# A change to a kernel

A Trainium2 kernel in raw Bass. Each change is traced through the code before it is run; then its result is given, and at the end why.

## The inputs

From the reference program:

~~~python
D_MODEL = 1024
BATCH = 1
SEQ = 256
DEPTH = 1
N_HEADS_ATTN = 8
HEAD_DIM = 64
ATTN_WIDTH = N_HEADS_ATTN * HEAD_DIM
IDX_HEADS = 8
IDX_DIM = 32
TOPK_MAX = 256
Q_BLOCK = 128
CONV_WIDTH = D_MODEL - ATTN_WIDTH
CONV_GROUPS = 8
CONV_K = 3
MIX_WIDTH = ATTN_WIDTH + CONV_WIDTH
ROPE_THETA = 500000.0
ROPE_DIM = HEAD_DIM // 4
D_FF = ((-(-8 * D_MODEL // 3)) + 255) // 256 * 256
DEEPNORM_ALPHA = (2.0 * DEPTH) ** 0.25
DEEPNORM_BETA = (8.0 * DEPTH) ** -0.25
EPS = 1e-5
NEG_INF = -1e30
IN_SPLITS = (ATTN_WIDTH, HEAD_DIM, HEAD_DIM, IDX_HEADS * IDX_DIM, IDX_DIM, IDX_HEADS,
             CONV_WIDTH, CONV_WIDTH, CONV_WIDTH)
IN_COLS = sum(IN_SPLITS)
DEPTH_2 = 2
N_MIXERS = 4
N_PER_MIXER = tuple((DEPTH_2 - m + N_MIXERS - 1) // N_MIXERS for m in range(N_MIXERS))
PLE_DIM = 256
ROPE_THETA_2 = 10000.0
EPS_2 = 1e-6
D_FF_2 = (-((-8 * D_MODEL) // 3) + 255) // 256 * 256
GLA_HEADS = 4
GLA_DK = D_MODEL // 2
GLA_DV = D_MODEL
GLA_HK = GLA_DK // GLA_HEADS
def setup_inputs(seed=0):
    out = dict(first_inputs(seed))
    for name, value in second_inputs(seed + 1).items():
        if name != "x":
            out[name + "_2"] = value
    return out
def setup_inputs(seed=0):
    import zlib
    import numpy as np
    out = dict(_drawn_inputs(seed))
    spreads = {}
    factors = {'ple_norm_2': 5.684,
     'gla_b_gate_f_2': 8.0,
     'gla_b_gate_b_2': 8.0,
     'diff_g_q_2': 3.644,
     'diff_g_k_2': 3.703,
     'diff_lam_q1_2': 2.864,
     'diff_lam_k1_2': 5.567,
     'diff_lam_k2_2': 6.176,
     'diff_g_sub_2': 2.796}
    for name, (base, spread) in spreads.items():
        noise = np.random.default_rng([zlib.crc32(name.encode()), seed]).standard_normal(out[name].shape)
        drawn = base * np.exp(spread * noise) if base else spread * noise
        out[name] = jnp.asarray(drawn.astype(out[name].dtype))
    for name, factor in factors.items():
        out[name] = (out[name] * factor).astype(out[name].dtype)
    return out
~~~

## The kernel

This version passes the check below. Parts that the changes do not touch are left out, as marked.

~~~python
from contextlib import ExitStack
import numpy as np
import concourse.bass as bass
from concourse import mybir
F32 = mybir.dt.float32
F32R = mybir.dt.float32r
ALU = mybir.AluOpType
ACT = mybir.ActivationFunctionType
AX = mybir.AxisListType.X
P = 128
T = 256
D = 1024
KT = D // P
# ... lines 14 to 16 left out
HD = 64
# ... lines 18 to 32 left out
ROWS_A = [("b_ada", 48), ("ln1_g", 8), ("ln1_b", 8), ("ln2_g", 8), ("ln2_b", 8),
          ("attn_norm_g", 4), ("conv_norm_g", 4), ("conv_w", 12)]
ROWS_B = [("norm_mix_2", 16), ("norm_ffn_2", 16), ("ple_norm_2", 16), ("gla_b_gate_f_2", 4),
# ... lines 36 to 38 left out
    at, n = {}, 0
    for name, k in rows:
        at[name] = n
        n += k
    return at, n
COL_A, NA = column_of(ROWS_A)
COL_B, NB = column_of(ROWS_B)
CONSTS = [("ident", P), ("blk", P), ("rot_q", P), ("rot_i", P), ("rot_d", P), ("cos_q", T), ("sin_q", T),
          ("cos_i", T), ("sin_i", T), ("cos_d", T), ("sin_d", T), ("causal", 3 * P), ("gla_mask", 2 * P)]
COL_C, NC = column_of(CONSTS)
def shape_constants():
# ... lines 50 to 104 left out
        ph.s0, ph.j0, ph.tile0, ph.used0 = len(slabs), used["split"] // 4, tile, used[ph.by]
        if ph.slot is None:
            ph.slot = 1 - slot
        ph.landed, ph.free = [], []
# ... lines 109 to 119 left out
        ph.next = next((q for q in phases[n + 1:] if q.split), None) if ph.ahead else None
    return phases
PHASES = plan()
PH = {ph.name: ph for ph in PHASES}
# ... lines 124 to 149 left out
class Steps:
    def __init__(self, eng, own):
        self.eng, self.own, self.n = eng, own, {}
    def seen(self, sem, k=1):
        self.n[sem.name] = self.n.get(sem.name, 0) + k
    def next(self, sem, k=1):
        self.seen(sem, k)
        self.eng.wait_ge(sem, self.n[sem.name])
    def again(self, sem=None, less=0):
        sem = sem or self.own
        wait(self.eng, sem, self.n.get(sem.name, 0) - less)
    def did(self, ins, sem=None):
        sem = sem or self.own
        self.seen(sem)
        ins.then_inc(sem, 1)
    def link(self, ins, sem=None):
        self.did(ins, sem)
        self.again(sem)
class Banks:
# ... lines 169 to 173 left out
    def claim(self, b, sem):
        self.settle(b)
        self.n[sem.name] = self.n.get(sem.name, 0) + 1
        self.last[b.name] = (sem, self.n[sem.name])
        return self.n[sem.name]
# ... lines 179 to 181 left out
def build(nc, a, out, stop=None):
    ctx = ExitStack()
    with ctx:
# ... lines 185 to 199 left out
        const = sb("const", NC)
        ones = sb("ones", P)
        cols_a, cols_b = sb("cols_a", NA), sb("cols_b", NB)
        mod = sb("mod", 48)
        fold = sb("fold", 48)
        c_act = sb("c_act", 8)
# ... lines 206 to 215 left out
        res = sb("res", KT * T)
        om = sb("om", KT * T)
        ohi, olo = sb("ohi", KT * T, F32R), sb("olo", KT * T, F32R)
# ... lines 219 to 221 left out
        rstd = sb("rstd", T + 2)
        work = sb("work", 2048)
        acthi, actlo = sb("acthi", FT * T, F32R), sb("actlo", FT * T, F32R)
        U = place["acthi"]
        xin, pin = sb("xin", 2048, at=place["work"]), sb("pin", 1024, at=U)
        rows_a, rows_b, rows_c = (sb(f"rows_{n}", P, at=U + 1024 + P * i) for i, n in enumerate("abc"))
        early = [sb(f"early{i}", SLAB, at=U + 1408 + SLAB * i) for i in range(2)]
        sq, pp = sb("sq", 2048, at=U), sb("pp", 2048, at=U + 4096)
# ... lines 230 to 253 left out
        O = place["om"]
# ... lines 255 to 262 left out
        d_t1, d_t2 = sb("d_t1", 512, at=U + 10240), sb("d_t2", 512, at=U + 10752)
        d_nsq = sb("d_nsq", 2048, at=U)
        o_tok = sb("o_tok", 2048, at=O)
        G = [ctx.enter_context(nc.psum_tensor(f"gemm{i}", [P, 512], F32)) for i in range(4)]
        X = [ctx.enter_context(nc.psum_tensor(f"aux{i}", [P, 512], F32)) for i in range(4)]
        def sem(name):
# ... lines 269 to 274 stand in the diff
        hi_ready, lo_ready = sem("hi_ready"), sem("lo_ready")
        scaled_by_c, pool_summed, dve_summed = sem("scaled_by_c"), sem("pool_summed"), sem("dve_summed")
        z_done = sem("z_done")
        tile_done = sem("tile_done")
        dve_read = sem("dve_read")
        act_step, dve_step, pool_step = sem("act_step"), sem("dve_step"), sem("pool_step")
        setup_t, c_ready_t, c_ready, p_in = sem("setup_t"), sem("c_ready_t"), sem("c_ready"), sem("p_in")
        lam_sum, lam_exp = sem("lam_sum"), sem("lam_exp")
        om_ready, ohi_ready, olo_ready = sem("om_ready"), sem("ohi_ready"), sem("olo_ready")
        sq_ready, stat_done, sd_ready = sem("sq_ready"), sem("stat_done"), sem("sd_ready")
        squares_summed = sem("squares_summed")
        mean_done, mean_ready, centered, normed, res_ready = (
            sem("mean_done"), sem("mean_ready"), sem("centered"), sem("normed"), sem("res_ready"))
# ... lines 288 to 313 left out
        def C(name, n=P):
            return const[:, COL_C[name]:COL_C[name] + n]
        def A(name, t=0, n=1):
            return cols_a[:, COL_A[name] + t:COL_A[name] + t + n]
        def B(name, t=0, n=1):
            return cols_b[:, COL_B[name] + t:COL_B[name] + t + n]
        def tl(buf, t, n=1, w=T):
            if isinstance(t, int):
                return buf[:, t * w:(t + n) * w]
            return buf[:, bass.ds(t * w, n * w)]
        def bc(ap, n):
            w = ap.shape[1]
            return ap.rearrange("p (r n) -> p r n", r=1).to_broadcast([P, n, w])
        def v3(ap, n):
            return ap.rearrange("p (r n) -> p r n", r=n)
# ... lines 329 to 366 left out
        sources = {
# ... lines 368 to 371 left out
            "gate_up0": gate_up(a["w_gate"][0], 0, a["w_up"][0], 0), "down0": down(a["w_down"][0]),
            "gla_z": z_slab,
            "gla_q": columns(gla_in, 0), "gla_k": columns(gla_in, 512), "gla_v": columns(gla_in, 1024),
# ... lines 375 to 384 left out
        def on(name):
            return stop is None or PH[name].s0 < PH[stop].s0
# ... lines 387 to 401 left out
        def _(sp):
            sp.dma_start(rows_c[0:KT, :], a["c"][0].rearrange("(r n) -> r n", n=P)).then_inc(c_in, 16)
            sp.dma_start(ident, a["shape_constants"][:, 0:P]).then_inc(c_in, 16)
            for ph in PHASES:
# ... lines 406 to 409 left out
                if not ph.ring:
                    i = int(ph.name[3:]) - 2
                    for dst, src in sources[ph.name](0, early[i]):
                        sp.dma_start(dst, src).then_inc(early_in[i], 16)
                    continue
                def load(at, ph=ph):
                    slot = (ph.slot + at.parity) % 2
                    if ph.free[0 if at.it is not None else at.i] is not None:
                        by = {f[0] for f in (ph.free[1:] if at.it is not None else [ph.free[at.i]])}
                        assert len(by) == 1
                        done = reader_done[by.pop()]
                        sp.wait_ge(done, at.of([f[1] if f else 0 for f in ph.free]))
                    for dst, src in sources[ph.name](at.i, slot):
# ... lines 423 to 428 stand in the diff
                    sp.wait_ge(out_read, 2 * (tt + 1))
                    sp.dma_start(out[0, tt * P:(tt + 1) * P, :], tl(o_tok, tt, w=D)).then_inc(stored, 16)
                sp.wait_ge(stored, 16 * TT)
        @block.gpsimd
        def _(pool):
# ... lines 434 to 437 left out
            def rope_cosines(r):
                src, tiles, cos = ((2, (0, 1), "cos_q"), (4, (2, 3), "cos_q"), (8, (4, 7), None), (8, (5, 6), "cos_i"))[r]
                pool.wait_ge(rope_src, src)
                if r == 0:
                    pool.wait_ge(const_in, 16)
                if cos:
                    me.did(pool.tensor_tensor(v3(tl(rope_out, tiles[0], 2), 2), v3(tl(rope_in, tiles[0], 2), 2),
                                              bc(C(cos, T), 2), ALU.mult), rope_cos)
# ... lines 446 to 451 stand in the diff
            POOL_ROPES = {4: (2, 3)}
            def sum_slab(i):
                ph = PH[f"ada{i}"]
                w = raw[ph.slot]
                me.next(scaled_by_c)
                me.link(pool.tensor_tensor(w[:, 0:2048], w[:, 0:2048], w[:, 2048:4096], ALU.add))
                me.link(pool.tensor_tensor(w[:, 0:1024], w[:, 0:1024], w[:, 1024:2048], ALU.add))
                wait(pool, mod_done, half_free(i))
                pool.wait_ge(olo_ready, KT)
                me.did(pool.tensor_tensor(tl(macc, mod_half(i), w=512), w[:, 0:512], w[:, 512:1024], ALU.add), pool_summed)
            for i in POOL_SLABS:
                ph = PH[f"ada{i}"]
                if on(ph.name):
                    by, count = ph.free[0]
# ... lines 466 to 472 left out
            def ffn(k):
                ph = PH[f"gate_up{k}"]
                n0 = FT * k
                def body(at):
                    for j in range(2):
# ... lines 478 to 483 left out
                        if not (isinstance(t, int) and t == 0):
                            wait(pool, acthi_ready, n)
                            pool.tensor_tensor(tl(actlo, t - 1), tl(prod, 1 - j), tl(acthi, t - 1).bitcast(F32),
                                               ALU.subtract).then_inc(actlo_ready, 1)
                rounds(pool, ph, body)
                wait(pool, acthi_ready, n0 + FT)
                pool.tensor_tensor(tl(actlo, FT - 1), tl(prod, 1), tl(acthi, FT - 1).bitcast(F32),
                                   ALU.subtract).then_inc(actlo_ready, 1)
            SQ_BEFORE = {"gla_z": 4 + 4 + 4, "gate_up1": GH, "gate_up2": 4}
            def skip_squares(name):
                me.seen(sq_ready, SQ_BEFORE[name])
            def sum_squares():
                me.next(sq_ready, 2)
                me.did(pool.tensor_tensor(sq_sum[:, :], tl(sq, 0), tl(sq, 1), ALU.add))
                for t in range(2, KT):
                    me.next(sq_ready)
                    me.again()
                    ins = pool.tensor_tensor(sq_sum[:, :], sq_sum[:, :], tl(sq, t), ALU.add)
                    me.did(ins) if t < KT - 1 else me.did(ins, squares_summed)
            def ple(k):
                for t in range(KT):
                    me.next(ple_sig)
                    if t == 0:
                        me.next(pp_ready, KT)
# ... lines 508 to 516 stand in the diff
                for d in range(2):
                    me.link(pool.memset(seg[d][:, :], 1.0))
                    edge = 0 if d == 0 else CH - 1
                    me.did(pool.memset(v3(seg[d][:, :], 16)[:, :, edge:edge + 1], 0.0), seg_ready)
            if on("gla_r"):
                for d in range(2):
# ... lines 523 to 538 left out
            if on("diff_v"):
                for r in range(8):
# ... lines 541 to 544 left out
                    me.did(pool.tensor_tensor(v3(d_t1[:, :], 2), v3(tl(buf, t, 2), 2), bc(C("cos_d", T), 2),
                                              ALU.mult), qk_cos)
            if on("gate_up2"):
                skip_squares("gate_up2")
                sum_squares()
                ffn(2)
            if on("ple_proj2"):
                sum_squares()
                ple(2)
# ... lines 554 to 564 stand in the diff
                    ap = a[name]
                    flat_ap = ap.rearrange(" ".join("abc"[:len(ap.shape)]) + " -> (" + " ".join("abc"[:len(ap.shape)]) + ")")
                    act.dma_start(rows[n:n + k, :], flat_ap.rearrange("(r n) -> r n", n=P)).then_inc(params_in, 16)
                    n += k
            for n, name in enumerate(("diff_lam_q1_2", "diff_lam_k1_2", "diff_lam_q2_2", "diff_lam_k2_2")):
# ... lines 570 to 575 stand in the diff
                if q == 0:
                    act.wait_ge(landed[slot], at.of(ph.landed))
                act.activation(whi[hslot][:, q * w:(q + 1) * w], raw[slot][:, q * w:(q + 1) * w],
                               ACT.Copy).then_inc(hi_ready, 1)
            def ahead(ph, at, q):
                nxt = follow(ph, at)
                if nxt is None or not on(nxt[0].name):
                    return
                if q == 0:
                    wait(act, tile_done, at.lin(ph.tile0, ph.tiles))
                split(*nxt, q)
            def prep(order=range(KT), free=None, squares=False, then=None):
                if free:
                    wait(act, tile_done, free)
                for t in order:
                    me.next(om_ready)
                    me.did(act.activation(tl(ohi, t), tl(om, t), ACT.Copy), ohi_ready)
                    if then:
                        then(t)
                    if squares:
                        me.did(act.activation(tl(sq, t), tl(res, t), ACT.Square), sq_ready)
            def root(bank, n, scale, e, dst, done=stat_done, ready=sd_ready):
                me.next(done)
                me.link(act.activation(dst, bank[:, 0:n], ACT.Ln, bias=eps[:, e:e + 1], scale=scale))
                me.did(act.activation(dst, dst, ACT.Exp, scale=-0.5), ready)
            def roots(pairs, scale, e, done=stat_done, ready=sd_ready):
                for bank, dst in pairs:
                    me.next(done)
                    me.did(act.activation(dst, bank[:, :], ACT.Ln, bias=eps[:, e:e + 1], scale=scale))
                me.again()
                for bank, dst in pairs:
                    me.did(act.activation(dst, dst, ACT.Exp, scale=-0.5), ready)
            def group_root(groups, src, buf, scale, e, banks, then=None):
                for n, g in enumerate(groups):
                    me.next(mixed_ready, 2)
                    me.did(act.activation(tl(buf, 2 * g, 2), tl(src, 2 * g, 2), ACT.Square), sq_ready)
                if then:
                    then()
                roots([(banks[n], tl(buf, 2 * g, 2)) for n, g in enumerate(groups)], scale, e)
            act.wait_ge(set_zero, 3)
# ... lines 616 to 622 stand in the diff
                def one(ph, at, t):
                    wait(act, tile_done, at.lin(ph.tile0 + t + 1, ph.tiles))
                    bank, n = bank_of(ph, at, t)
                    kw = {"scale": scale_of(t)} if scale_of else {}
                    me.did(act.activation(dst_of(at, t), bank[:, 0:n], ACT.Copy, **kw), sem_)
                return one
            def gemm(name, one=None, after=None):
                if not on(name):
                    return
                ph = PH[name]
                def body(at):
                    for t in range(ph.tiles):
                        for q in quarters(ph, t):
                            ahead(ph, at, q)
                        if one:
                            one(ph, at, t)
                        if after:
                            after(at, t)
                rounds(act, ph, body)
            def scale_by_c(i):
                ph = PH[f"ada{i}"]
                act.wait_ge(side_in, 16 * (POOL_SLABS.index(i) + 1))
                for k in range(KT):
                    w = raw[ph.slot][:, 512 * k:512 * (k + 1)]
                    ins = act.activation(w, w, ACT.Copy, scale=c_act[:, k:k + 1])
                me.did(ins, scaled_by_c)
            gemm("in_q", evac(lambda at, t: tl(rope_in, t), rope_src))
# ... lines 650 to 666 left out
            if on("ada11"):
                group_root((2, 3), mixed, mix_sq, 1.0 / HD, 0, X[0:2])
                prep(order=(4, 5, 6, 7), free=PH["in_gb"].tile0 + 4)
                scale_by_c(7)
                for i in range(NH + 1):
                    if i < NH:
                        me.next(max_ready)
                        for qt, (c0, n) in enumerate(((0, P), (P, 2 * P))):
                            ap = logit[:, 384 * (i % 2) + c0:384 * (i % 2) + c0 + n]
                            ins = act.activation(ap, ap, ACT.Exp, bias=neg_max[:, 2 * (i % 2) + qt:2 * (i % 2) + qt + 1],
                                                 accum_out=sums[:, 2 * (i % 2) + qt:2 * (i % 2) + qt + 1])
                        me.did(ins, exp_done)
                    if i >= 1:
# ... lines 680 to 682 left out
                        me.did(act.activation(tl(prob_t, (i - 1) % 2, w=384), G[2 + (i - 1) % 2][:, 0:384],
                                              ACT.Copy), pt_ready)
            if on("out0"):
                group_root((0, 1), mixed, mix_sq, 1.0 / HD, 0, X[0:2],
                           lambda: [split(PH["out0"], At(0), q) for q in range(4)])
                prep(order=(0, 1, 2, 3))
            gemm("out0")
            def layer_norm(n, squares):
                for t in range(0, KT, 2):
                    me.next(centered)
# ... lines 693 to 702 stand in the diff
                n0 = FT * k
                def high(n, t, j):
                    wait(act, prod_done, n + 1)
                    act.activation(tl(acthi, t), tl(prod, j), ACT.Copy).then_inc(acthi_ready, 1)
                def after(at, t):
                    if t % 2 == 0:
# ... lines 709 to 713 left out
                    act.activation(tl(sg, j), tl(gt, j), ACT.Silu).then_inc(silu_done, 1)
                    if not (isinstance(m, int) and m == 0):
                        high(n - 1, m - 1, 1 - j)
                gemm(f"gate_up{k}", after=after)
# ... lines 718 to 722 left out
            if on("gla_z"):
                layer_norm(1, True)
                root(X[0], T + 2, 1.0 / D, 1, rstd[:, :])
            gemm("gla_q")
            gemm("gla_k")
            if on("gla_v"):
                for d in range(2):
                    act.wait_ge(la_read, 2 * d + 2)
                    me.link(act.activation(g_b[d][:, :], g_la[d][:, :], ACT.Abs))
                    me.link(act.activation(g_b[d][:, :], g_b[d][:, :], ACT.Exp, scale=-1.0))
                    me.did(act.activation(g_b[d][:, :], g_b[d][:, :], ACT.Ln, bias=ones[:, 0:1]), lg_ready)
            def v_dst(buf):
                return lambda at, t: buf[:, t * D + at.i * 512:t * D + at.i * 512 + 512]
            v_scale = lambda t: rstd[:, T + t:T + t + 1]
            if on("gla_v"):
                act.wait_ge(z_ready, 1)
            ph = PH["gla_v"]
            v_evac = evac(v_dst(g_v), v_ready, v_scale)
            def gla_after(at, t):
                if at.i == 1 and t == 0:
                    for d in range(2):
                        me.next(b_ready)
                        me.did(act.activation(g_la[d][:, :], g_b[d][:, :], ACT.Exp, scale=1.0 / TAU), grow_ready)
                        me.did(act.activation(g_ke[d][:, :], g_b[d][:, :], ACT.Exp, scale=-1.0 / TAU), grow_ready)
                if at.i == 1 and t == 1:
                    for d in range(2):
                        me.next(dist_ready)
                        me.did(act.activation(g_b[d][:, :], g_b[d][:, :], ACT.Exp, scale=1.0 / TAU), fall_ready)
# ... lines 751 to 768 left out
            def ple(k):
# ... lines 770 to 774 left out
                def after(at, t):
# ... lines 776 to 786 left out
            for base, name in ((0, "diff_q"), (4, "diff_k")):
                def after(at, t, base=base):
# ... lines 789 to 802 left out
            if on("out2"):
                for i in range(NH + 1):
                    if i < NH:
                        me.next(max_ready)
                        for c in range(2):
                            for qt in range(2):
# ... lines 809 to 811 left out
                                ins = act.activation(tl(d_p, 4 * (i % 2) + 2 * c + qt),
                                                     G[2 * (i % 2) + c][:, qt * T:(qt + 1) * T], ACT.Exp,
                                                     bias=neg_max[:, n:n + 1], scale=HD ** -0.5,
# ... lines 815 to 829 left out
        def _(dve):
            me = Steps(dve, dve_step)
            def low(ph, at, q):
# ... lines 833 to 835 left out
                dve.tensor_tensor(wlo[hslot][:, q * w:(q + 1) * w], raw[slot][:, q * w:(q + 1) * w],
                                  whi[hslot][:, q * w:(q + 1) * w].bitcast(F32), ALU.subtract).then_inc(lo_ready, 1)
            def gemm(name, one=None, after=None):
                if not on(name):
                    return
                ph = PH[name]
                def body(at):
                    for t in range(ph.tiles):
                        nxt = follow(ph, at)
                        if nxt is not None and on(nxt[0].name):
                            for q in quarters(ph, t):
                                low(*nxt, q)
                        if one:
                            wait(dve, tile_done, at.lin(ph.tile0 + t + 1, ph.tiles))
                            one(at, t, bank_of(ph, at, t)[0])
                        if after:
                            after(at, t)
                rounds(dve, ph, body)
            def prep(make, order=range(KT), free=None):
                if free:
                    wait(dve, tile_done, free)
                def rest(t):
                    me.next(ohi_ready)
                    me.did(dve.tensor_tensor(tl(olo, t), tl(om, t), tl(ohi, t).bitcast(F32), ALU.subtract), olo_ready)
                last = None
                for t in order:
                    me.did(make(t), om_ready)
                    if last is not None:
                        rest(last)
                    last = t
                rest(last)
            def modulate(i):
                ph = PH[f"ada{i}"]
                if ph.ring:
                    src, came = raw[ph.slot], (landed[ph.slot], ph.landed[0])
                else:
                    src, came = early[i - 2], (early_in[i - 2], 16)
# ... lines 873 to 875 left out
                me.link(dve.tensor_scalar(acc, src[:, 0:512], c_act[:, 0:1], None, ALU.mult))
                for k in range(1, KT - 1):
                    me.link(dve.scalar_tensor_tensor(acc, src[:, 512 * k:512 * (k + 1)], c_act[:, k:k + 1], acc,
                                                     ALU.mult, ALU.add))
                k = KT - 1
                me.did(dve.scalar_tensor_tensor(acc, src[:, 512 * k:512 * (k + 1)], c_act[:, k:k + 1], acc,
                                                ALU.mult, ALU.add), dve_summed)
            dve.wait_ge(set_zero, 3)
# ... lines 884 to 906 stand in the diff
                bank = G[2 + layer]
                me.link(dve.tensor_copy(tl(p_hi, layer, w=512), bank[:, :]))
                me.did(dve.tensor_tensor(tl(p_lo, layer, w=512), bank[:, :], tl(p_hi, layer, w=512).bitcast(F32),
                                         ALU.subtract), dve_read)
            me.did(dve.memset(v3(upad[:, :], 4)[:, :, 0:2], 0.0))
            lam4 = lam_in[:, :].rearrange("p (e s n) -> p e s n", e=2, s=2)
            me.link(dve.tensor_tensor(lam4[:, :, 0, :], lam4[:, :, 0, :], lam4[:, :, 1, :], ALU.mult))
            me.did(dve.tensor_reduce(lam[:, 0:2], lam4[:, :, 0, :], AX, ALU.add), lam_sum)
            me.next(lam_exp)
            me.link(dve.tensor_tensor(lam[:, 4:5], lam[:, 3:4], lam[:, 2:3], ALU.subtract))
            me.link(dve.tensor_scalar(lam[:, 4:5], lam[:, 4:5], -LAMBDA_INIT, None, ALU.add))
            me.did(dve.tensor_scalar(lam[:, 5:6], B("diff_g_sub_2"), 1.0 - LAMBDA_INIT, None, ALU.mult))
            def rope(r):
# ... lines 920 to 925 left out
                else:
                    t = (0, 2, None, 5)[r]
                    me.did(dve.tensor_tensor(v3(tl(mixed, t, 2), 2), v3(bank[:, :], 2),
                                             bc(C("sin_i" if r == 3 else "sin_q", T), 2), ALU.mult), rot_read)
                    pairs = ((t, 2),)
                me.next(rope_cos)
                me.again(rot_read)
                for t, n in pairs:
                    ins = dve.tensor_tensor(tl(rope_out, t, n), tl(rope_out, t, n), tl(mixed, t, n), ALU.add)
                me.did(ins, roped)
            gemm("in_q")
# ... lines 937 to 941 left out
            if on("in_gc"):
# ... lines 943 to 945 left out
                me.link(dve.tensor_scalar(v3(vtok[:, :], 2)[:, :, 64:72], v3(vtok[:, :], 2)[:, :, 64:72],
# ... lines 947 to 986 left out
            def group_make(src, buf, gain):
                def make(t):
                    if t % 2 == 0:
                        me.next(sd_ready)
                    return dve.scalar_tensor_tensor(tl(om, t), tl(src, t), gain(t), tl(buf, t), ALU.mult, ALU.mult)
                return make
            if on("ada11"):
# ... lines 994 to 997 left out
                for i in range(NH + 2):
# ... lines 999 to 1011 left out
                    if 1 <= i <= NH:
                        me.next(exp_done)
                        s = (i - 1) % 2
                        me.link(dve.reciprocal(rsum[:, 2 * s:2 * s + 2], sums[:, 2 * s:2 * s + 2]))
# ... lines 1016 to 1023 left out
                me.link(dve.tensor_tensor(mod[:, 16:48], X[3][:, 16:48], A("b_ada", 16, 32), ALU.add), mod_read)
                me.link(dve.tensor_scalar(mod[:, 32:40], mod[:, 32:40], 1.0, None, ALU.add))
                me.did(dve.tensor_tensor(fold[:, 0:8], A("ln1_g", 0, 8), mod[:, 32:40], ALU.mult))
                me.link(dve.tensor_tensor(fold[:, 8:16], A("ln1_b", 0, 8), mod[:, 32:40], ALU.mult))
                me.did(dve.tensor_tensor(fold[:, 8:16], fold[:, 8:16], mod[:, 24:32], ALU.add))
# ... lines 1029 to 1031 left out
                me.link(dve.tensor_tensor(fold[:, 40:48], A("ln2_b", 0, 8), B("norm_mix_2", 0, 8), ALU.mult))
            if on("out0"):
                for q in range(4):
                    low(PH["out0"], At(0), q)
                me.again(mixed_ready)
                prep(mix_make, order=(0, 1, 2, 3))
            def residual(gate=None):
                def one(at, t, bank):
                    m = at.lin(t, PH_tiles[0])
                    if gate is None:
                        ins = dve.tensor_tensor(tl(res, m), bank[:, 0:T], tl(res, m), ALU.add)
                    else:
                        g = mod[:, gate + m:gate + m + 1] if isinstance(m, int) else mod[:, bass.ds(m + gate, 1)]
                        ins = dve.scalar_tensor_tensor(tl(res, m), bank[:, 0:T], g, tl(res, m), ALU.mult, ALU.add)
                    ins.then_inc(dve_read, 1)
                return one
            PH_tiles = [4]
            def add_to_residual(name, gate=None):
                PH_tiles[0] = PH[name].tiles
                gemm(name, residual(gate))
                if on(name):
                    me.seen(dve_read, PH[name].tiles * PH[name].n)
            add_to_residual("out0", 16)
            def layer_norm(n):
                me.again(dve_read)
                me.next(mean_done)
                me.link(dve.tensor_scalar(mean[:, :], X[0][:, 0:T], 1.0 / D, None, ALU.mult), mean_ready)
                for t in range(0, KT, 2):
                    me.did(dve.tensor_tensor(v3(tl(res, t, 2), 2), v3(tl(res, t, 2), 2), bc(mean[:, :], 2),
# ... lines 1061 to 1073 stand in the diff
                me.again(dve_read)
                me.again(ple_added)
                prep(lambda t: dve.tensor_scalar(tl(om, t), tl(res, t), gain(t), None, ALU.mult), free=free)
            def ffn(k):
                if not on(f"gate_up{k}"):
                    return
                n0 = FT * k
                def one(at, t, bank):
# ... lines 1082 to 1087 left out
                    else:
                        ins = dve.tensor_tensor(dst, bank[:, 0:T], rstd[:, 0:T], ALU.mult)
                    ins.then_inc(gate_in if t % 2 == 0 else up_in, 1)
                gemm(f"gate_up{k}", one)
                if k == 0:
                    dve.wait_ge(res_ready, KT)
                add_to_residual(f"down{k}", 40 if k == 0 else None)
            def ple(k):
                if not on(f"ple_proj{k}"):
                    return
                rms(lambda t: B("ple_norm_2", KT * (k - 1) + t), PH[f"gate_up{k}"].tile0 + 4 * PH[f"gate_up{k}"].n)
                gemm(f"ple_proj{k}")
                root()
                def add(t):
                    me.next(ple_prod)
                    me.did(dve.tensor_tensor(tl(res, t), tl(res, t), tl(prod, t % 2), ALU.add), ple_added)
                def one(at, t, bank):
                    m = 4 * at.i + t
                    wait(dve, ple_sig, KT * (k - 1) + m - 1)
                    me.did(dve.tensor_tensor(tl(gt, t % 2), bank[:, 0:T], rstd[:, 0:T], ALU.mult), ple_in)
                    if m:
                        add(m - 1)
                gemm(f"ple_gate{k}", one)
                add(KT - 1)
# ... lines 1112 to 1114 left out
            if on("gla_z"):
# ... lines 1116 to 1118 left out
                for o in (0, 32):
                    ins = dve.tensor_tensor(g_z[o:o + RANK, :], X[1][o:o + RANK, 0:T], rstd[o:o + RANK, 0:T], ALU.mult)
# ... lines 1121 to 1168 left out
            if on("out1"):
# ... lines 1170 to 1195 left out
                def make(t):
                    if t % 4 == 0:
                        me.next(sd_ready)
                    if t % 2 == 0:
                        me.next(gated)
                    return dve.scalar_tensor_tensor(tl(om, t), tl(g_r, t), B("gla_g_out_2", t % 2), tl(g_rs, t // 2),
                                                    ALU.mult, ALU.mult)
                prep(make, free=PH["gla_r"].tile0 + 8)
            if on("out1"):
                dve.wait_ge(res_ready, 2 * KT)
# ... lines 1206 to 1229 left out
            for base, name in ((0, "diff_q"), (4, "diff_k")):
                def after(at, t, base=base):
# ... lines 1232 to 1282 left out
        def _(pe):
# ... lines 1284 to 1294 left out
            def gemm(name, freed, shape="plain", olo_from=None, order=range(KT), after=None, before=None):
# ... lines 1296 to 1299 left out
                def body(at):
# ... lines 1301 to 1306 left out
                    for t in range(ph.tiles):
# ... lines 1308 to 1331 left out
                        for n_, k in enumerate(ks):
                            if first and t == 0 and olo_from is not None:
                                pe.wait_ge(olo_ready, olo_from + n_ + 1)
# ... lines 1335 to 1339 left out
                            else:
                                src = {"down": (acthi, actlo), "ple": (p_hi, p_lo)}.get(shape, (ohi, olo))
# ... lines 1342 to 1344 left out
                        if after:
                            after(at, t)
# ... lines 1347 to 1363 left out
            def stats(tok=False):
                banks.claim(X[0], sd_ready)
                me.next(squares_summed)
                me.seen(sq_ready, KT)
                ins = pe.matmul(X[0][:, 0:T], ones[:, :], sq_sum[:, :], start=True, stop=True)
                for tt in range(TT if tok else 0):
                    ins = pe.matmul(X[0][:, T + tt:T + tt + 1], sq_sum[:, tt * P:(tt + 1) * P], ones[:, 0:1],
                                    start=True, stop=True, skip_group_check=True)
                ins.then_inc(stat_done, 1)
            def group_stats(groups, mat, buf, ready_banks):
                for n, g in enumerate(groups):
                    bank = ready_banks[n % len(ready_banks)]
                    banks.claim(bank, sd_ready)
                    me.next(sq_ready)
                    pe.matmul(bank[:, :], mat, tl(buf, 2 * g, 2), start=True, stop=True).then_inc(stat_done, 1)
            def modulation(i):
                ph = PH[f"ada{i}"]
                pe.wait_ge(pool_summed if i in POOL_SLABS else dve_summed, ph.used0 + 1)
                for m in range(4):
                    o = 512 * mod_half(i) + P * m
                    ins = pe.matmul(X[3][:, 4 * i + m:4 * i + m + 1], macc[:, o:o + P], ones[:, 0:1],
                                    start=True, stop=True, skip_group_check=True)
                ins.then_inc(mod_done, 1)
            pe.wait_ge(c_in, 32)
            banks.claim(X[3], c_ready)
# ... lines 1389 to 1395 stand in the diff
                                           tl(xin, tt, w=D)[:, (2 * n + k) * P:(2 * n + k + 1) * P], ident)
# ... lines 1397 to 1409 stand in the diff
            for layer in range(2):
                bank = G[2 + layer]
                banks.claim(bank, dve_read)
                for k in range(2):
                    for tt in range(TT):
                        o = layer * 512 + tt * 256 + k * P
                        ins = pe.transpose(bank[:, k * T + tt * P:k * T + (tt + 1) * P], pin[:, o:o + P], ident)
                ins.then_inc(setup_t, 1)
            banks.claim(X[3], mod_read)
            gemm("in_q", rope_src, olo_from=0)
            gemm("in_idx", rope_src)
            def rotate(r):
                bank = X[(0, 1, 2, 0)[r]]
                banks.claim(bank, rot_read)
# ... lines 1424 to 1439 left out
            if on("ada5"):
                modulation(4)
            if on("in_hc"):
                pe.wait_ge(roped, 4)
                for h in range(IH):
                    banks.claim(G[h % 4], relu_done)
# ... lines 1446 to 1450 left out
            gemm("in_hc", dve_read)
            if on("ada6"):
                modulation(5)
            gemm("in_gb", mixed_ready)
            if on("ada11"):
                group_stats((2, 3), C("blk"), mix_sq, X[0:2])
                def scores(i):
                    banks.claim(G[i % 2], score_read)
# ... lines 1459 to 1490 left out
            def mean_sums(tiles):
                for t in tiles:
                    if t == 0:
                        banks.claim(X[0], mean_ready)
                    pe.wait_ge(dve_read, STREAM[0] + t + 1)
                    ins = pe.matmul(X[0][:, 0:T], ones[:, :], tl(res, t), start=(t == 0), stop=(t == KT - 1))
                    if t == KT - 1:
                        ins.then_inc(mean_done, 1)
            def layer_norm():
                mean_sums(range(KT - 1, KT))
                banks.claim(X[1], sd_ready)
                for t in range(KT):
                    if t % 2 == 0:
                        me.next(sq_ready)
                    ins = pe.matmul(X[1][:, 0:T], ones[:, :], tl(sq, t), start=(t == 0), stop=(t == KT - 1))
                ins.then_inc(stat_done, 1)
            if on("out0"):
                group_stats((0, 1), C("blk"), mix_sq, X[0:2])
            OPERANDS = [8]
            STREAM = [banks.n[dve_read.name]]
            gemm("out0", dve_read, olo_from=8, order=(4, 5, 6, 7, 0, 1, 2, 3),
                 after=lambda at, t: mean_sums([4 * at.i + t - 1]) if 4 * at.i + t else None)
            def ffn(k, stat):
                if not on(f"gate_up{k}"):
                    return
                def after(at, t):
                    if stat and t == 0 and at.it is None and at.i == 0:
                        stats()
                gemm(f"gate_up{k}", gate_in, shape="gate_up", olo_from=next_operand(), after=after)
                STREAM[0] = banks.n[dve_read.name]
# ... lines 1521 to 1523 left out
                gemm(f"down{k}", dve_read, shape="down", before=before,
                     after=lambda at, t: mean_sums([KT - 2]) if k == 0 and at.it is None and at.i == KT - 1 else None)
            def ple(k):
# ... lines 1527 to 1530 left out
                stats()
                gemm(f"ple_gate{k}", ple_in, olo_from=start)
            if on("gate_up0"):
                layer_norm()
            ffn(0, False)
# ... lines 1536 to 1542 stand in the diff
                banks.claim(X[1], z_ready)
                for k in range(KT):
                    pe.wait_ge(olo_ready, start + k + 1)
# ... lines 1546 to 1552 stand in the diff
                for b in range(4):
                    banks.claim(X[b], la_read)
                    for half in range(2):
                        t = 2 * (b % 2) + half
                        ins = pe.matmul(X[b][:, half * T:(half + 1) * T],
                                        wgate[32 * (b // 2):32 * (b // 2) + RANK, P * t:P * (t + 1)],
                                        g_z[32 * (b // 2):32 * (b // 2) + RANK, :], start=True, stop=True)
                    ins.then_inc(la_done, 1)
            gemm("gla_k", dve_read)
            gemm("gla_v", v_ready, shape="token")
            gemm("gla_r", r_ready)
            if on("out1"):
# ... lines 1565 to 1567 left out
                def outputs(h):
                    bank = X[2 + h % 2]
                    banks.claim(bank, go_read)
# ... lines 1571 to 1589 left out
                for h in range(GH + 1):
                    if h < GH:
                        banks.claim(G[0], gs_read)
# ... lines 1593 to 1598 left out
                        banks.claim(G[1], kt_ready)
# ... lines 1600 to 1641 left out
            for base, name in ((0, "diff_q"), (4, "diff_k")):
                def after(at, t, base=base):
# ... lines 1644 to 1719 left out
~~~

## The check

Each version is built for the chip and then run in the instruction-level simulator with its race detector on. The run must end, and the outputs must be finite and agree with the reference within bounds. A version can fail by a data race, a semaphore race, a deadlock, NaN or inf, wrong values, a read of memory that it has not written, or a refusal by the build. The simulator fills memory that was never written with NaN and refuses most reads of bytes that still belong to an earlier tile.

## Change 1, to the kernel above

~~~diff
--- before.py
+++ after.py
@@ -269,6 +269,8 @@
             return ctx.enter_context(nc.semaphore(name))
         landed = [sem("landed0"), sem("landed1")]
         side_in = sem("side_in")
+        late_scaled = sem("late_scaled")
+        res_in, mod_set = sem("res_in"), sem("mod_set")
         c_in, early_in = sem("c_in"), [sem("early_in0"), sem("early_in1")]
         params_in, gates_in, const_in, x_in = sem("params_in"), sem("gates_in"), sem("const_in"), sem("x_in")
         set_zero = sem("set_zero")
@@ -423,6 +425,7 @@
                         sp.dma_start(dst, src).then_inc(landed[slot], 16)
                 rounds(sp, ph, load)
                 if ph.name == "ada1":
+                    sp.wait_ge(params_in, 16 * (len(ROWS_A) + len(ROWS_B) + 4))
                     sp.dma_start(v3(xin[:, :], 2), a["x"][0].rearrange("(t p) n -> p t n", p=P)).then_inc(x_in, 16)
             if stop is None:
                 for tt in range(TT):
@@ -446,6 +449,12 @@
                 else:
                     pool.tensor_tensor(tl(rope_out, 4), tl(rope_in, 4), C("cos_q", T), ALU.mult)
                     me.did(pool.tensor_tensor(tl(rope_out, 7), tl(rope_in, 7), C("cos_i", T), ALU.mult), rope_cos)
+            if on("in_q"):
+                pool.wait_ge(res_in, 4)
+                pool.wait_ge(mod_set, 1)
+                for t in range(KT):
+                    me.did(pool.tensor_scalar(tl(om, t), tl(res, t), mod[:, 8 + t:9 + t], mod[:, t:t + 1],
+                                              ALU.mult, ALU.add), om_ready)
             if on("in_v"):
                 rope_cosines(0)
                 rope_cosines(1)
@@ -508,9 +517,16 @@
                     if t >= 2:
                         pool.wait_ge(ple_added, KT * (k - 1) + t - 1)
                     me.did(pool.tensor_tensor(tl(prod, t % 2), tl(sg, t % 2), tl(pp, t), ALU.mult), ple_prod)
+            def late_tiles(n):
+                pool.wait_ge(sd_ready, (5, 6)[n])
+                for t in (4, 6):
+                    me.did(pool.tensor_tensor(v3(tl(res, t, 2), 2), v3(tl(res, t, 2), 2), bc(rstd[:, 0:T], 2),
+                                              ALU.mult), late_scaled)
             if on("gate_up0"):
+                late_tiles(0)
                 ffn(0)
             if on("gla_z"):
+                late_tiles(1)
                 skip_squares("gla_z")
                 sum_squares()
                 pool.wait_ge(z_ready, 1)
@@ -554,11 +570,6 @@
         @block.scalar
         def _(act):
             me = Steps(act, act_step)
-            act.wait_ge(c_ready_t, 1)
-            me.did(act.activation(c_act[:, :], X[3][:, 48:56], ACT.Silu), c_ready)
-            act.dma_start(const[:, P:NC], a["shape_constants"][:, P:NC]).then_inc(const_in, 16)
-            act.dma_start(pin[:, :].rearrange("p (l t n) -> p l t n", l=2, t=2),
-                          a["p_2"].rearrange("l b (t p) n -> p l (b t) n", p=P)).then_inc(p_in, 16)
             for rows, spec in ((rows_a, ROWS_A), (rows_b, ROWS_B)):
                 n = 0
                 for name, k in spec:
@@ -570,6 +581,16 @@
                 act.dma_start(lam_in[:, n * HD:(n + 1) * HD], a[name].to_broadcast([P, HD])).then_inc(params_in, 16)
             act.dma_start(wgate[0:RANK, :], a["gla_w_gate_f_2"][0]).then_inc(gates_in, 16)
             act.dma_start(wgate[32:32 + RANK, :], a["gla_w_gate_b_2"][0]).then_inc(gates_in, 16)
+            act.wait_ge(c_ready_t, 1)
+            me.did(act.activation(c_act[:, :], X[3][:, 48:56], ACT.Silu), c_ready)
+            act.wait_ge(params_in, 16 * (len(ROWS_A) + len(ROWS_B) + 4))
+            for n, bank in enumerate((X[0], X[1], X[2], G[1])):
+                me.next(setup_t)
+                me.did(act.activation(tl(res, n, w=512), bank[:, :], ACT.Copy), res_in)
+            act.wait_ge(early_in[1], 16)
+            act.dma_start(const[:, P:NC], a["shape_constants"][:, P:NC]).then_inc(const_in, 16)
+            act.dma_start(pin[:, :].rearrange("p (l t n) -> p l t n", l=2, t=2),
+                          a["p_2"].rearrange("l b (t p) n -> p l (b t) n", p=P)).then_inc(p_in, 16)
             def split(ph, at, q):
                 slot, w = (ph.slot + at.parity) % 2, ph.cols // 4
                 hslot = (ph.j0 + at.parity) % 2
@@ -616,7 +637,12 @@
             if on("in_q"):
                 for q in range(4):
                     split(PH["in_q"], At(0), q)
-                prep()
+                act.wait_ge(mod_set, 1)
+                me.again(res_in)
+                for t in range(KT):
+                    me.did(act.activation(tl(ohi, t), tl(res, t), ACT.Identity, bias=mod[:, t:t + 1],
+                                          scale=mod[:, 8 + t:9 + t]), ohi_ready)
+                    me.seen(om_ready)
             act.wait_ge(lam_sum, 1)
             me.did(act.activation(lam[:, 2:4], lam[:, 0:2], ACT.Exp), lam_exp)
             def evac(dst_of, sem_, scale_of=None):
@@ -693,10 +719,14 @@
                     me.did(act.activation(tl(sq, t, 2), tl(res, t, 2), ACT.Square), sq_ready)
                 root(X[1], T, 1.0 / D, 0, rstd[:, 0:T])
                 g, b = (fold[:, 16:24], fold[:, 24:32]) if n == 0 else (A("ln2_g", 0, 8), A("ln2_b", 0, 8))
-                def then(t):
-                    me.link(act.activation(tl(res, t), tl(res, t), ACT.Identity, bias=b[:, t:t + 1],
-                                           scale=g[:, t:t + 1]), res_ready)
-                prep(free=PH["out0" if n == 0 else "down0"].tile0 + 8, squares=squares, then=then)
+                prep(free=PH["out0" if n == 0 else "down0"].tile0 + 8)
+                for t in range(KT + 1):
+                    if t < KT:
+                        me.did(act.activation(tl(res, t), tl(res, t), ACT.Identity, bias=b[:, t:t + 1],
+                                              scale=g[:, t:t + 1]), res_ready)
+                    if squares and t:
+                        me.again(res_ready, less=int(t < KT))
+                        me.did(act.activation(tl(sq, t - 1), tl(res, t - 1), ACT.Square), sq_ready)
             def ffn(k):
                 if not on(f"gate_up{k}"):
                     return
@@ -884,23 +914,24 @@
             dve.wait_ge(c_ready, 1)
             modulate(0)
             modulate(1)
-            for n, bank in enumerate((X[0], X[1], X[2], G[1])):
-                me.next(setup_t)
-                me.did(dve.tensor_copy(tl(res, n, w=512), bank[:, :]), dve_read)
+            dve.wait_ge(setup_t, 5)
+            me.seen(setup_t, 5)
+            me.did(dve.tensor_copy(cols_b[:, :], G[0][:, P:P + NB]))
+            me.did(dve.tensor_copy(cols_a[:, :], G[0][:, 0:NA]), dve_read)
             modulate(2)
             modulate(3)
-            me.next(setup_t)
-            me.did(dve.tensor_copy(cols_b[:, :], G[0][:, P:P + NB]))
-            me.did(dve.tensor_copy(cols_a[:, :], G[0][:, 0:NA]), dve_read)
             dve.wait_ge(mod_done, 4)
             me.again(dve_read)
             me.link(dve.tensor_tensor(mod[:, 0:16], X[3][:, 0:16], A("b_ada", 0, 16), ALU.add), mod_read)
-            me.link(dve.tensor_scalar(mod[:, 8:16], mod[:, 8:16], 1.0, None, ALU.add))
+            me.did(dve.tensor_scalar(mod[:, 8:16], mod[:, 8:16], 1.0, None, ALU.add), mod_set)
             if on("in_q"):
-                prep(lambda t: dve.tensor_scalar(tl(om, t), tl(res, t), mod[:, 8 + t:9 + t], mod[:, t:t + 1],
-                                                 ALU.mult, ALU.add))
                 for q in range(4):
                     low(PH["in_q"], At(0), q)
+                for t in range(KT):
+                    dve.wait_ge(om_ready, t + 1)
+                    me.seen(om_ready)
+                    me.next(ohi_ready)
+                    me.did(dve.tensor_tensor(tl(olo, t), tl(om, t), tl(ohi, t).bitcast(F32), ALU.subtract), olo_ready)
             me.did(dve.tensor_scalar(res[:, :], res[:, :], ALPHA, None, ALU.mult))
             for layer in range(2):
                 me.next(setup_t)
@@ -1061,13 +1092,17 @@
                                              ALU.subtract), centered)
                 me.next(sd_ready)
                 me.again(centered)
-                for t in range(0, KT, 2):
-                    me.did(dve.tensor_tensor(v3(tl(res, t, 2), 2), v3(tl(res, t, 2), 2), bc(rstd[:, 0:T], 2),
-                                             ALU.mult))
-                me.again()
+                def scaled_tiles(t):
+                    if t in (0, 2):
+                        me.link(dve.tensor_tensor(v3(tl(res, t, 2), 2), v3(tl(res, t, 2), 2), bc(rstd[:, 0:T], 2),
+                                                  ALU.mult))
+                    elif t in (4, 6):
+                        me.next(late_scaled)
                 g, b = (fold[:, 0:8], fold[:, 8:16]) if n == 0 else (fold[:, 32:40], fold[:, 40:48])
-                prep(lambda t: dve.tensor_scalar(tl(om, t), tl(res, t), g[:, t:t + 1], b[:, t:t + 1], ALU.mult, ALU.add),
-                     free=PH["out0" if n == 0 else "down0"].tile0 + 8)
+                def make(t):
+                    scaled_tiles(t)
+                    return dve.tensor_scalar(tl(om, t), tl(res, t), g[:, t:t + 1], b[:, t:t + 1], ALU.mult, ALU.add)
+                prep(make, free=PH["out0" if n == 0 else "down0"].tile0 + 8)
             def root():
                 me.next(sd_ready)
             def rms(gain, free):
@@ -1389,7 +1424,7 @@
             pe.transpose(X[3][:, 48:56], rows_c[0:KT, :], ident[0:KT, 0:KT]).then_inc(c_ready_t, 1)
             pe.wait_ge(x_in, 16)
             for n, bank in enumerate((X[0], X[1], X[2], G[1])):
-                banks.claim(bank, dve_read)
+                banks.claim(bank, res_in)
                 for k in range(2):
                     for tt in range(TT):
                         ins = pe.transpose(bank[:, k * T + tt * P:k * T + (tt + 1) * P],
@@ -1397,13 +1432,11 @@
                 ins.then_inc(setup_t, 1)
             pe.wait_ge(set_zero, 3)
             banks.claim(X[3], mod_read)
-            for i in range(2):
-                modulation(i)
             pe.wait_ge(params_in, 16 * (len(ROWS_A) + len(ROWS_B) + 4))
             banks.claim(G[0], dve_read)
             pe.transpose(G[0][:, 0:NA], rows_a[0:NA, :], ident[0:NA, 0:NA])
             pe.transpose(G[0][:, P:P + NB], rows_b[0:NB, :], ident[0:NB, 0:NB]).then_inc(setup_t, 1)
-            for i in range(2, 4):
+            for i in range(4):
                 modulation(i)
             pe.wait_ge(const_in, 16)
             pe.wait_ge(p_in, 16)
@@ -1536,7 +1569,6 @@
             if on("gla_z"):
                 layer_norm()
                 start = next_operand()
-                stats(tok=True)
                 ph = PH["gla_z"]
                 slot = ph.slot
                 pe.wait_ge(landed[slot], ph.landed[0])
@@ -1546,7 +1578,7 @@
                     ins = pe.matmul(X[1][0:48, 0:T], raw[slot][:, 48 * k:48 * (k + 1)], tl(om, k),
                                     start=(k == 0), stop=(k == KT - 1))
                 ins.then_inc(z_done, 1)
-            gemm("gla_q", dve_read)
+            gemm("gla_q", dve_read, after=lambda at, t: stats(tok=True) if t == 0 else None)
             if on("gla_k"):
                 pe.wait_ge(z_ready, 1)
                 pe.wait_ge(gates_in, 32)
~~~

### Trace

1. The diff in order.
 - Semaphores `late_scaled`, `res_in`, `mod_set` are new.
 - SP: the `xin` load waits for all of `params_in`.
 - Pool: it computes `om` from `res` and `mod` (8 × `om_ready`), and `late_tiles` scales `res` tiles 4-7 by `rstd` before `ffn(0)` and before the `gla_z` squares.
 - ACT setup: parameter DMAs come first, then `c_act`, four PSUM copies into `res` (`res_in`), then the `const` and `pin` DMAs after `early_in[1]`.
 - ACT `in_q`: `ohi` comes directly from `res`. ACT `layer_norm`: the `res` update and the squares follow `prep`.
 - DVE setup: no `res` copies, `setup_t` is waited at 5, `mod_set` is added, `olo` uses Pool's `om`.
 - DVE `layer_norm`: it scales tiles 0-3 and waits for Pool on 4-7.
 - PE: four claims move to `res_in`, the modulations follow the parameter transposes, and `stats(tok=True)` moves after tile 0 of `gla_q`.

2. Can startup form a cycle? ACT issues every parameter DMA before any wait, so SP's wait for `params_in` is met. The target, `16 * (len(ROWS_A) + len(ROWS_B) + 4)`, is PE's own. Each DMA adds its full 16, and the wait is for the total of all of them, which is the form the Trainium skill's DMA page needs for landed data. ACT then waits `c_ready_t`, which needs `c_in` 32 from SP's first two DMAs. PE takes `x_in`, does the transposes of four banks (`setup_t` 1-4), waits `set_zero`, and transposes the parameters (`setup_t` 5). None of these needs a DVE step.

3. DVE runs `modulate(0)`, `modulate(1)`, then waits for 5. Does PE need DVE before 5? `banks.claim(X[3], mod_read)` settles the earlier `c_ready` claim, and `banks.claim(G[0], dve_read)` has no earlier claimant. Both `modulation` calls now come after 5. `modulate(2)` may need half 0 of `macc` back (its lines are left out). PE gives that by `modulation(0)`, whose `dve_summed` 1 has already been issued. No cycle.

4. Counts. ACT's `me.next(setup_t)` waits 1, 2, 3, 4, in the bank order X[0], X[1], X[2], G[1]. DVE's `me.seen(setup_t, 5)` makes its next waits 6 and 7, the two `pin` layers. On `dve_read`, the claimants are G[0] → 1, G[2] → 2, G[3] → 3. DVE increments once for `cols_a`, then twice for the layers. `res_in` reaches 4 in claim order. `STREAM` is taken from `banks.n`, so it shifts with these.

5. Could the late `const` and `pin` DMAs block? ACT waits `early_in[1]` 16, the value `modulate(3)` uses. SP's early loads have no ring wait. PE waits `const_in` and `p_in` only after modulation 3, and nothing in ACT's wait needs that. `pin` occupies U to U+1024, the rows start at U+1024, and the early slabs at U+1408, so they stay disjoint.

6. `om` and `ohi` for `in_q`. Pool waits `res_in` 4 and `mod_set` 1. ACT waits `mod_set` and `me.again(res_in)`, which is 4. Both columns of `mod` are complete then: the first add is linked before the +1 instruction that carries `mod_set`. Pool's operands are all SBUF, with two fp32 `[P,1]` scalars, so no PSUM access arises. ACT's fused rounding can differ from Pool's two steps, but `olo = om - ohi` absorbs the difference.

7. Is DVE's in-place `res * ALPHA` safe against those readers? DVE has waited `om_ready` 1 to 8 and `ohi_ready` 1 to 8 by then, so Pool and ACT have both finished reading. Writers of `om_ready`: Pool gives 1-8, and DVE's later `prep` gives 9 on. DVE waited 8 before its own, so no wait mixes the two sources. ACT's eight `me.seen(om_ready)` start its next wait at 9.

8. DVE now does `low` before `olo`. ACT splits all four quarters before waiting `mod_set`, and DVE issued `mod_set` earlier. Pool's new block needs only ACT and DVE setup. All three advance, and PE receives `olo_ready` 1-8 for `in_q`.

9. `late_tiles` hardcodes `sd_ready` 5 and 6. The increments are two from `group_root((2, 3))`, two from `group_root((0, 1))`, and one from the first layer norm: 5. The second layer norm gives 6, and the `gla_z` root gives 7. `SQ_BEFORE["gla_z"]` of 4+4+4 fits the same sequence. At 5, ACT has waited every `centered`, and its squares were consumed by PE before `stat_done`. Pool's in-place writes to tiles 4-7 follow every earlier access.

10. `late_scaled`: Pool gives 2 per norm, and DVE takes 1 at t=4 and 2 at t=6, then 3 and 4. Tiles 5 and 7 lie in the same pairs. For t=0 and 2, `me.link` waits for completion before `om` is made. Can `rstd` be overwritten while Pool still reads it? Pool's read leads to `late_scaled`, to DVE's `om_ready`, to ACT's `prep`, so both later roots follow it. In the second norm Pool has finished `ffn(0)` first, and `down0` needs that work anyway.

11. ACT's deferred `res` update starts after all eight `om_ready`, so DVE has finished reading. At t=1, `again(res_ready, less=1)` waits for the first update before squaring tile 0. A middle trip, t=4, waits for four updates and squares tile 3. At t=8, `less=0` waits for all and squares tile 7. In norm 1 these values have 8 added by the running count. `sq` overlays `acthi`, and `prep`'s `free` already waited for `down0`'s eight tiles. The earlier squares were read before `stat_done`. There are still eight single increments for Pool's sum.

12. Moving `stats`: does anything before `gla_q` tile 0 need `rstd`? The z matmuls read raw weights and `om`. DVE waits for root 7 before scaling z, but PE does not wait `z_ready` until `gla_k`. Tile 0 of `gla_q` needs weights and a gemm bank. The split lines for this transition are partly left out, but ACT's printed path has no `gla_q` split after the root. PE therefore reaches tile 0, then `stats`, and ACT's root receives `stat_done`. DVE evacuates tile 0 afterwards.

13. Claim order there: X[1] by the norm is `sd_ready` 6, then X[1] by `z_ready`, then X[0] by `sd_ready` 7, the count ACT produces. Would `after` run more than once? `gla_q` has 512 columns, `columns(gla_in, 0)` to 512, and a 512-column half over eight k tiles is 4096 per partition. That gives four tiles in one slab, consistent with `gla_k` starting at 512. `plan` itself is left out.

14. Weighing. No deadlock, unordered access or count error follows from the printed lines. The riskiest access is Pool's in-place scaling of `res` tiles 4-7. It is closed by `pool.wait_ge(sd_ready, (5, 6)[n])` before it and `me.next(late_scaled)` after it. The moved `stats` leans on hidden ring lines but shows no cycle. The forecast is a pass.

Verdict before the run: it passes the check (chance of passing: 86 in 100).

### Result

The version passed the check.

## Why change 1 passed

A near version failed with a data race:

~~~text
RaceCondition: Single-core race (core 0)
READ(res_72) without proper synchronization with prior op WRITE(res_72) which is Activation instruction #25, but this READ is only synchronized with Activation instructions through #24.
Prior Instruction I-1194 : ACT Activation wait:S[setup_t]>=1 out=[dt.float32@res_72_set:[[2048, 128], [1, 512]]] in=[dt.float32@aux0_set:[[512, 128], [1, 512]], 0, 1, 0] func=ActivationFunctionType.Copy  update:S[res_in]++1
[cut]
~~~

From that version to this one:

~~~diff
--- before.py
+++ after.py
@@ -639,4 +639,5 @@
                     split(PH["in_q"], At(0), q)
                 act.wait_ge(mod_set, 1)
+                me.again(res_in)
                 for t in range(KT):
                     me.did(act.activation(tl(ohi, t), tl(res, t), ACT.Identity, bias=mod[:, t:t + 1],
~~~

ACT now writes `res` itself, with four copies that each add to `res_in`, and later reads it for `ohi`. The place that could most easily break is that ACT-to-ACT read. `me.again(res_in)` keeps it right by waiting for `res_in` 4.

The near version differs only by lacking that line, and its run failed. The prior write is Activation #25, the `ACT.Copy` from `aux0` into `res` with `update:S[res_in]++1`; the READ is covered only through #24. The message does not print the reader. It is likely the `ohi` activation at t=0, since Pool's reads follow `pool.wait_ge(res_in, 4)`. The remaining wait, `mod_set`, likely covers ACT only through the `c_act` activation, because DVE waited `c_ready` but never `res_in`.

The deciding rule comes from the message: issue order on ACT does not synchronise a write with a later read. The Trainium skill's VectorE page says likewise that a same-engine read-after-write needs a semaphore. It also reports that one intervening VectorE op removed the stale read. Here ACT issues four `split` activations in between, so harm on a chip from the missing wait is unclear and not run.

Before the change DVE wrote both `res` and `om`, and ACT's `prep` read only `om`, after `om_ready`.

The trace in hindsight. The forecast was right. Step 6 decided the exposed access: it cites `me.again(res_in)`, "which is 4", though without saying that ACT waits there on its own copies. Step 14 ranked another access, Pool's scaling of `res` tiles 4-7, as riskiest.

The recount holds: `sd_ready` is 2+2+1 = 5, then 6 and 7; `late_scaled` is 2 per norm; the t=4 trip waits for four updates.

Steps 2 (who raises `set_zero`), 3 (the `macc` wait), 12 (DVE's wait before scaling z, and where `gla_q` is split) and 13 (`gla_q` taken as one slab) lean on left-out lines. The pass settles, for the simulator, that these places neither deadlock nor race.

To carry over. When the writer of a buffer moves onto the engine that later reads it, check that a wait covers that engine's own write, such as a wait on its own completion count; a wait on another engine's signal covers that write only if the other engine had waited for it, directly or through others.
